# Two transformer layers: four gated attention branches, output projection, squared-ReLU feed-forward

A Trainium2 kernel in Tile, and a series of changes to it. Each change is traced through the code, then its result is given.

The kernel runs `L = 2` layers over `T = 304` token columns with activations held feature-major in SBUF. From the fifth on, each step of `queue` has its 128 x 1024 weight block loaded by DMA four steps ahead and split two steps ahead into `hi` and `lo_t`; the PE then sums three products per block into a PSUM bank of tag `mm`. Generator lanes such as `setup_lane` and `lane_a` advance between the halves of the steps and issue tables, softmax and attention. `Norm` gathers sums and squares, `stats()` turns them into mean and reciprocal deviation, and `fold` and its callers apply them after the projection matmul. Tracked data dependences and the slot counts of each tag order the engines; `behind` adds only issue-order edges.

## The inputs

The reference program's inputs, by name, type and shape:

~~~text
x_prompt: float32 [1, 256, 1024]
x_sample: float32 [1, 32, 1024]
cache_mla_kv: float32 [2, 1, 128, 128]
cache_mla_pe: float32 [2, 1, 128, 32]
cache_sb_k: float32 [2, 1, 128, 4, 64]
cache_sb_v: float32 [2, 1, 128, 4, 64]
cache_diff_k: float32 [2, 1, 128, 4, 2, 32]
cache_diff_v: float32 [2, 1, 128, 4, 64]
cache_dsa_k: float32 [2, 1, 128, 4, 64]
cache_dsa_v: float32 [2, 1, 128, 4, 64]
cache_dsa_kidx: float32 [2, 1, 128, 32]
meta: float32 [16, 1024]
ln_in_g: float32 [1024]
ln_in_b: float32 [1024]
w_in: float32 [2, 1024, 7112]
mla_qnorm_g: float32 [2, 256]
mla_w_uq: float32 [2, 256, 384]
mla_kvnorm_g: float32 [2, 128]
mla_w_uk: float32 [2, 128, 4, 64]
mla_w_uv: float32 [2, 128, 4, 64]
diff_lambda: float32 [2, 4, 32]
diff_subln_g: float32 [2, 64]
rel_bias: float32 [32, 8]
w_br: float32 [2, 4, 256, 1024]
w_out: float32 [2, 1024, 1024]
ln1_g: float32 [2, 1024]
ln1_b: float32 [2, 1024]
w_ff1: float32 [2, 1024, 4096]
b_ff1: float32 [2, 4096]
w_ff2: float32 [2, 4096, 1024]
b_ff2: float32 [2, 1024]
ln2_g: float32 [2, 1024]
ln2_b: float32 [2, 1024]
~~~

## The kernel

This version passes the check below. Parts that the changes do not touch are left out, as marked.

~~~python
import math
from contextlib import ExitStack
import numpy as np
import concourse.bass as bass
import concourse.tile as tile
from concourse import mybir
from concourse._compat import with_exitstack
F32 = mybir.dt.float32
F32R = mybir.dt.float32r
BF16 = mybir.dt.bfloat16
AF = mybir.ActivationFunctionType
OP = mybir.AluOpType
AX = mybir.AxisListType
PSUM = bass.MemoryType.PSUM
L = 2
D = 1024
KT = 8
NM, NP, NS, NPAST = 16, 256, 32, 128
TP = NM + NP
T = TP + NS
KW = TP + NPAST + NS
ALPHA = (2 * L) ** 0.25
RMS_EPS, LN_EPS = 1e-6, 1e-5
NEG = -1e30
TOPK_P, TOPK_S = 64, (NPAST + NS) // 4
RL = 335
RP = RL + 64
CG = [(16 + 64 * c, 80 + 64 * c) for c in range(4)]
PLACE = [0, 1, 3, 2]
C_ID, C_DUP64, C_DUP32, C_BLK, C_CS, C_SEL = 0, 128, 256, 384, 512, 512
C_N = C_CS + 304
P_LN = 16
P_QN, P_KVN, P_SUB, P_L1G, P_L1B, P_F1B, P_F2B, P_L2G, P_L2B, P_N = 0, 2, 3, 4, 12, 20, 52, 60, 68, 76
BLK = {}
for _n, _c in (('misc', 1), ('qi', 2), ('dq', 2), ('dk', 2), ('dv', 2), ('cq', 2), ('ck', 2), ('cv', 2),
               ('bq', 2), ('bk', 2), ('bv', 2), ('acq', 2), ('ackv', 1), ('uq', 1), ('gate', 32),
               ('br', 8), ('out', 8), ('ff1', 32), ('ff2', 32)):
    BLK[_n] = (sum(v[1] for v in BLK.values()), _c)
NCH = sum(v[1] for v in BLK.values())
OUTS = {'y': (D, T), 'ckv': (L, 128, T), 'kpe': (L, 32, T), 'sbk': (L, 256, T), 'sbv': (L, T, 256),
        'dfk': (L, 256, T), 'dfv': (L, T, 256), 'dsk': (L, 256, T), 'dsv': (L, T, 256), 'ki': (L, 32, T)}
@with_exitstack
def trunk(ctx: ExitStack, tc, I, O):
    nc = tc.nc
    PE, ACT, DVE, POOL, SP = nc.tensor, nc.scalar, nc.vector, nc.gpsimd, nc.sync
    ep = lambda *a, **k: ctx.enter_context(tc.tile_pool(*a, **k))
# ... lines 47 to 52 left out
    def bank2(name):
        return ps.tile([128, 2, 512], F32, name=name, tag="at", bufs=2)
    def bank(name):
        return ps.tile([128, 512], F32, name=name, tag="mm", bufs=4)
    def a_tile(shape, name, dt=F32):
        return sb.tile(shape, dt, name=name, tag="a", bufs=8)
    def g_tile(shape, name, dt=F32):
        return sb.tile(shape, dt, name=name, tag="g", bufs=8)
    def o_tile(shape, name, dt=F32):
        return sb.tile(shape, dt, name=name, tag="o", bufs=4)
    def e_tile(shape, name, dt=F32):
        return sb.tile(shape, dt, name=name, tag="e", bufs=7)
    def s_tile(shape, name):
        return sb.tile(shape, F32, name=name, tag="s", bufs=12)
    def behind(inst, first):
        if first is not None:
            tc.add_manual_dep(inst.ins, first.ins.name, mybir.DependencyInfo(
                mybir.DependencyClass.NoSync, mybir.DependencyReason.DATA), reason="issue order")
        return inst
    vec = cst.tile([128, P_LN + L * P_N], F32, name="vec")
    con = cst.tile([128, C_N], F32, name="con")
    rb = g_tile([32, RL + 8], "rb")
    ident = con[:, C_ID:C_ID + 128]
    dup64 = con[:, C_DUP64:C_DUP64 + 128]
    dup32 = con[:, C_DUP32:C_DUP32 + 128]
    blk64 = con[:, C_BLK:C_BLK + 128]
    CS = con[:, C_CS:C_CS + T]
    ones = cst.tile([128, 128], F32, name="ones")
    trir = cst.tile([128, 128], F32R, name="trir")
    DVE.memset(ones, 1.0 / D)
    nones = cst.tile([128, 128], F32R, name="nones")
    DVE.tensor_scalar(nones, ones, -1.0 * D, None, op0=OP.mult)
    negb = cst.tile([128, 512], BF16, name="negb")
    identb = cst.tile([128, 128], BF16, name="identb")
    xh = cst.tile([128, KT, T + 2], F32R, name="xh")
    xl = cst.tile([128, KT, T + 2], F32R, name="xl")
    PT0 = cst.tile([128, 4, TP], F32, name="PT0")
    PT1 = cst.tile([128, 4, 192], F32, name="PT1")
    PT2 = cst.tile([128, 4, 96], F32, name="PT2")
    PTP = cst.tile([128, 4, 32], F32, name="PTP")
    dscr = dr.tile([2, 2, 128, RP + 1], F32, name="dscr")
    bias_c = [[cst.tile([128, 2, w], F32, name=f"bc{b}{c}") for c, (_, w) in enumerate(CG)] for b in range(2)]
    bias_s = [cst.tile([128, NPAST + NS], F32, name=f"bs{b}") for b in range(2)]
    bias_m = [cst.tile([128, NM], F32, name=f"bm{b}") for b in range(2)]
    tabs = {}
    def table(b):
        tab = tabs[b] = g_tile([128, 2, RL], "tab")
        p = bank2("tabp")
        for j in range(2):
            for half in range(2):
                h = 4 * b + PLACE[2 * j + half]
                PE.matmul(p[64 * half:64 * half + 64, j, :RL], rb[:, RL + h:RL + h + 1].to_broadcast([32, 64]),
                          rb[:, 0:RL], start=True, stop=True)
        ACT.activation(tab, p[:, :, :RL], AF.Copy)
    def setup_lane():
        yield
        SP.dma_start(con, I['con'])
        yield
        negf, tri = e_tile([128, 512], "negf"), e_tile([128, 128], "tri")
        SP.dma_start(tri, I['tri'])
        SP.dma_start(negf, I['neg'])
        ACT.activation(negb, negf, AF.Copy)
        ACT.activation(trir, tri, AF.Copy)
        ACT.activation(identb, ident, AF.Copy)
        for b in (1, 0):
            tab = tabs[b]
            base = dscr.offset + b * 2 * 128 * (RP + 1)
            for half in range(2):
                SP.dma_start(bass.AP(tensor=dscr.tensor, offset=base + half * 64 * (RP + 1) + (64 if half == 0 else 0),
                                     ap=[[RP + 1, 64], [128 * (RP + 1), 2], [1, RL]]),
                             tab[64 * half:64 * half + 64])
            yield
            for c in (3, 2, 1, 0):
                q0, w = CG[c]
                SP.dma_start(bias_c[b][c], bass.AP(tensor=dscr.tensor, offset=base + 64 + 271 - q0,
                                                   ap=[[RP, 128], [128 * (RP + 1), 2], [1, w]]))
            for t, w, k in ((bias_s[b], NPAST + NS, 271 - NPAST), (bias_m[b], NM, 271)):
                for j in range(2):
                    SP.dma_start(t[64 * j:64 * j + 64], bass.AP(
                        tensor=dscr.tensor, offset=base + j * 128 * (RP + 1) + 64 + k,
                        ap=[[64 * RP, 2], [RP, 32], [1, w]]))
            yield
    steps = []
    class Step:
        def __init__(self, l, name, i, mm, after=None, now=False, pre=None, mid=None, lo=DVE, hold=0, lag=1, one=None):
            self.l, self.c, self.mm, self.after, self.pre, self.mid = l, BLK[name][0] + i, mm, after, pre, mid
            self.lo, self.hold, self.lag, self.one, self.n = lo, hold, 0 if now else lag, one, 0
    def load(st):
        st.raw = wp.tile([128, 1024], F32, name="raw", tag="raw", bufs=4)
        SP.dma_start(st.raw, I['w'][st.l, st.c])
    def split(st):
        st.hi = wp.tile([128, 1024], F32R, name="whi", tag="whi", bufs=3)
        ACT.activation(st.hi, st.raw, AF.Copy)
        st.lo_t = wp.tile([128, 1024], F32R, name="wlo", tag="wlo", bufs=3)
        st.lo.tensor_tensor(st.lo_t, st.raw, st.hi.bitcast(F32), OP.subtract)
    def mm3(out, st, wcol, mh, ml, start, stop):
        PE.matmul(out, st.hi[:, wcol], mh, start=start, stop=False)
        PE.matmul(out, st.hi[:, wcol], ml, start=False, stop=False)
        PE.matmul(out, st.lo_t[:, wcol], mh, start=False, stop=stop)
    def rsqrt(v, n, out=None):
        y = out if out is not None else e_tile([128, T], "y")[:, :n]
        ACT.activation(y, v, AF.Ln)
        ACT.activation(y, y, AF.Exp, scale=-0.5)
        DVE.scalar_tensor_tensor(v, v, -0.5, y, op0=OP.mult, op1=OP.mult)
        DVE.tensor_tensor(v, v, y, OP.mult)
        rsqrt.last = DVE.scalar_tensor_tensor(y, v, 1.5, y, op0=OP.add, op1=OP.mult)
        return y
    class Norm:
        def __init__(self, r, c0, g, b):
            self.r, self.c0, self.g, self.b = r, c0, g, b
            t = g_tile([128, 2, T], "nsum")
            self.s = [t[:, i] for i in range(2)]
        def rk(self, kt):
            return self.r[kt // 4][:, kt % 4, self.c0:T]
        def part(self, kt, eng, operand=True):
            if operand:
                self.operand_of(kt)
            self.sums(kt, eng, eng)
        def operand_of(self, kt):
            c0, g, r = self.c0, vec[:, self.g + kt:self.g + kt + 1], self.rk(kt)
            if kt == 0:
                for a, sign in ((0, -1.0), (1, 1.0)):
                    gb, h = vec[:, self.g + 8 * a:self.g + 8 * a + 8], xh[:, :, T + a]
                    ACT.activation(h, gb, AF.Copy, scale=sign)
                    DVE.scalar_tensor_tensor(xl[:, :, T + a], gb, sign, h.bitcast(F32), op0=OP.mult, op1=OP.subtract)
            ACT.activation(xh[:, kt, c0:T], r, AF.Copy, scale=g)
            DVE.scalar_tensor_tensor(xl[:, kt, c0:T], r, g, xh[:, kt, c0:T].bitcast(F32),
                                     op0=OP.mult, op1=OP.subtract)
        def sums(self, kt, e2, e1):
            r = self.rk(kt)
            s1, s2 = (s[:, self.c0:] for s in self.s)
            if kt == 0:
                ACT.activation(s2, r, AF.Square)
                e1.tensor_copy(s1, r)
            else:
                sq = e_tile([128, T], "sq")[:, self.c0:]
                ACT.activation(sq, r, AF.Square)
                Norm.last_sum = e1.tensor_tensor(s1, s1, r, OP.add)
                e2.tensor_tensor(s2, s2, sq, OP.add)
        def sums_early(self, kt):
            r, s1 = self.rk(kt), self.s[0]
            if kt == 0:
                self.sq, self.p = [], bank2("st")
            sq = e_tile([128, T], "sq")
            ACT.activation(sq, r, AF.Square)
            self.sq.append(sq)
            if kt == 1:
                DVE.tensor_tensor(s1, self.rk(0), r, OP.add)
            elif kt:
                DVE.tensor_tensor(s1, s1, r, OP.add)
        def square_sum(self, kt):
            PE.matmul(self.p[:, 1, :T], ones, self.sq[kt], start=kt == 0, stop=kt == 7, skip_group_check=True)
        def stats(self):
            c0 = self.c0
            if hasattr(self, 'p'):
                p = self.p
                PE.matmul(p[:, 0, c0:T], ones, self.s[0][:, c0:], start=True, stop=True, skip_group_check=True)
            else:
                p = bank2("st")
                for i in range(2):
                    PE.matmul(p[:, i, c0:T], ones, self.s[i][:, c0:], start=True, stop=True)
            self.mu, self.rs = (s[:, c0:] for s in self.s)
            v, mm = (e_tile([128, T], k)[:, c0:] for k in ("v", "mm"))
            ACT.activation(mm, p[:, 0, c0:T], AF.Square)
            ACT.activation(self.mu, p[:, 0, c0:T], AF.Copy)
            self.first = DVE.scalar_tensor_tensor(v, p[:, 1, c0:T], LN_EPS, mm, op0=OP.add, op1=OP.subtract)
            rsqrt(v, T - c0, out=self.rs)
            self.last = rsqrt.last
        def center(self, kt, eng):
            i = eng.tensor_tensor(self.rk(kt), self.rk(kt), self.mu, OP.subtract)
            if eng is DVE:
                behind(i, self.first if kt < 3 else self.last)
            return i
        def scale(self, kt, eng):
            eng.tensor_tensor(self.rk(kt), self.rk(kt), self.rs, OP.mult)
        def gain(self, kt):
            DVE.scalar_tensor_tensor(self.rk(kt), self.rk(kt), vec[:, self.g + kt:self.g + kt + 1], self.rs,
                                     op0=OP.mult, op1=OP.mult)
        def operand(self, kt):
            b, h = vec[:, self.b + kt:self.b + kt + 1], xh[:, kt, self.c0:T]
            ACT.activation(h, self.rk(kt), AF.Identity, bias=b)
            DVE.scalar_tensor_tensor(xl[:, kt, self.c0:T], self.rk(kt), b, h.bitcast(F32),
                                     op0=OP.add, op1=OP.subtract)
        def fold(self, p, a, scale=1.0, bias=None):
            c0 = self.c0
            gb = s_tile([128, 2], "gb")
            if bias is None:
                DVE.tensor_scalar(gb[:, 1:2], p[:, T + 1:T + 2], scale, None, op0=OP.mult)
            else:
                DVE.tensor_tensor(gb[:, 1:2], p[:, T + 1:T + 2], bias, OP.add)
            u = e_tile([128, T], "u")
            behind(DVE.scalar_tensor_tensor(u[:, a:], self.mu[:, a - c0:], p[:, T:T + 1], p[:, a:T],
                                            op0=OP.mult, op1=OP.add), self.last)
            return u, gb[:, 1:2]
    norm = [None]
    def layer(l):
        c0 = 0 if l == 0 else NM
        pv = P_LN + l * P_N
        pcol = lambda k: vec[:, pv + k:pv + k + 1]
        nm = norm[0]
        R = {}
        done = set()
        lock = [None]
        def add(*a, **k):
            steps.append(Step(l, *a, **k))
            return steps[-1]
        def feat(name, i, after, width, fold=False, **k):
            box = {}
            def one(st, kt, k):
                if st.n == 0:
                    box['p'] = bank("fp")
                w = slice(c0 if width == 'q' else 0, T + 2 if fold else T)
                PE.matmul(box['p'][:, w], (st.lo_t if k == 2 else st.hi)[:, 128 * kt:128 * kt + 128],
                          (xl if k == 1 else xh)[:, kt, w], start=st.n == 0, stop=st.n == 3 * KT - 1)
                st.n += 1
            def mm(st, half):
                for kt in range(4 * half, 4 * half + 4):
                    for k in range(3):
                        one(st, kt, k)
            k['one'] = one
            return add(name, i, mm, lambda st: after(box['p']), **k)
        def q_after(dst, scale, nrm):
            def after(p):
                if nrm is None:
                    ACT.activation(dst()[:, c0:T], p[:, c0:T], AF.Copy, scale=scale)
                else:
                    u, b = nrm.fold(p, c0, scale)
                    DVE.tensor_tensor(u[:, c0:], u[:, c0:], nrm.rs[:, c0 - nrm.c0:], OP.mult)
                    ACT.activation(dst()[:, c0:T], u[:, c0:], AF.Identity, scale=scale, bias=b)
            return after
        def k_after(t, j, out_name, past):
            def after(p):
                k = t()
                ACT.activation(k[:, j, 0:TP], p[:, 0:TP], AF.Copy)
                DVE.tensor_copy(k[:, j, TP + NPAST:KW], p[:, TP:T])
                o = O[out_name][l].rearrange("(j p) t -> p j t", p=128)
                SP.dma_start(o[:, j, 0:TP], k[:, j, 0:TP])
                SP.dma_start(o[:, j, TP:T], k[:, j, TP + NPAST:KW])
            return after
        def v_steps(blk, key, **kw):
            def after(i):
                def f(p):
                    t = R[key, i] = sb.tile([128, T], F32, name="vf", tag="vf", bufs=1)
                    ACT.activation(t, p[:, 0:T], AF.Copy)
                    done.add((key, i))
                return f
            for i in range(2):
                feat(blk, i, after(i), 'k', **kw)
        def lane_v():
            for key, out_name, past in (('VC', 'dfv', 2), ('VD', 'dsv', 0), ('VB', 'sbv', 1)):
                for i in range(2):
# ... lines 304 to 311 left out
                    for ti, t0 in enumerate((0, 128, 176)):
                        PE.transpose(p[:, 128 * ti:128 * ti + 128], t[:, t0:t0 + 128], ident)
                    ACT.activation(vt[:, 0:2, c], p[:, 0:256].rearrange("p (a b) -> p a b", a=2), AF.Copy)
                    DVE.tensor_copy(vt[0:64, 2, c], p[64:128, 256:384])
                o = O[out_name][l]
# ... lines 317 to 321 left out
        GROUPS = [3, 2, 1, 0, 's'] + (['m'] if l == 0 else [])
# ... lines 323 to 338 left out
        def softmax(src, n, w):
            mx = s_tile([128, 2], "mx")
            DVE.tensor_reduce(mx[:, :n], src, axis=AX.X, op=OP.max, negate=True)
            sm = s_tile([128, 2], "sm")
            e = e_tile([128, 2, w], "e")
            for j in range(n):
                ACT.activation(e[:, j], src[:, j], AF.Exp, bias=mx[:, j:j + 1], accum_out=sm[:, j:j + 1])
            rc = s_tile([128, 2], "rc")
            DVE.reciprocal(rc[:, :n], sm[:, :n])
            for j in range(n):
                DVE.tensor_scalar(e[:, j], e[:, j], rc[:, j:j + 1], None, op0=OP.mult)
            return e
        def put_pt(g, e, w):
            p = bank("tp")
            def turn(c, j, k0, kn):
                off = 0 if kn > 64 or k0 == 0 else 64
                PE.transpose(p[0:off + kn, c:c + 128], e[:, j, k0 - off:k0 + kn], ident)
                return p[off:off + kn]
# ... lines 357 to 397 left out
        def av_pt(vt):
            return lambda h: [(vt[:, 0, 64 * h:64 * h + 64], PT0[:, PLACE[h], c0:TP], c0, TP),
                              (vt[:, 1, 64 * h:64 * h + 64], PT1[:, PLACE[h]], 80, TP),
                              (vt[:, 2, 64 * h:64 * h + 64], PT2[:, PLACE[h]], 208, T),
                              (vt[:, 3, 64 * h:64 * h + 64], PTP[:, PLACE[h]], TP, T)]
        def av_pair(p, j, terms):
            tt = [terms(2 * j), terms(2 * j + 1)]
            n = len(tt[0])
            for i in range(n):
                for half in range(2):
                    vv, pp, a, b = tt[half][i]
                    PE.matmul(p[64 * half:64 * half + 64, j, a:b], vv, pp, start=i == 0, stop=True,
                              skip_group_check=True)
        def av(terms):
            po = bank2("av")
            for j in range(2):
                av_pair(po, j, terms)
            return po
        def o_put(key, src):
            o = R[key] = o_tile([128, 2, 2, T], key, F32R)
            ACT.activation(o[:, 0, :, c0:], src, AF.Copy)
            DVE.tensor_tensor(o[:, 1, :, c0:], src, o[:, 0, :, c0:].bitcast(F32), OP.subtract)
            done.add(key)
        def need(*keys):
            while not all(k in done for k in keys):
                yield
        def take(name):
            while lock[0] is not None:
                yield
            lock[0] = name
        def rope(p, scale, a, out):
            DVE.scalar_tensor_tensor(out, p[64:96, a:T], scale, CS[64:96, a:], op0=OP.mult, op1=OP.mult)
            t = e_tile([128, T], "t2")[64:96, a:]
            DVE.scalar_tensor_tensor(t, p[96:128, a:T], scale, CS[96:128, a:], op0=OP.mult, op1=OP.mult)
            POOL.tensor_tensor(out, out, t, OP.add)
        def misc_after(p):
# ... lines 434 to 445 left out
            KPE = R['KPE'] = R['SEL'][:, 864:]
# ... lines 447 to 449 left out
        def lane_d():
# ... lines 451 to 462 left out
            WI = sb.tile([128, 18], F32, name="WI", tag="WI", bufs=1)
# ... lines 464 to 469 left out
            def run_rounds(n):
                for f in rounds[:n]:
                    f()
                del rounds[:n]
# ... lines 474 to 497 left out
            def select(g, acc, w):
# ... lines 499 to 501 left out
                wk = sb.tile([128, 2, w], F32, name="wk", tag="wk", bufs=1)
                ACT.activation(wk[:, 0], p[:, :w], AF.Copy)
                n = (TOPK_S if g == 's' else TOPK_P) // 8
                def rnd(i):
                    def f():
                        m8 = s_tile([128, 8], "m8")
                        DVE.max(m8, wk[:, i % 2])
                        DVE.match_replace(wk[:, 1 - i % 2], in_to_replace=m8, in_values=wk[:, i % 2], imm_value=-3e38)
                        if i == n - 1:
                            sel = sels[g]
                            DVE.tensor_scalar(sel, wk[:, 1 - i % 2], -1e38, NEG, op0=OP.is_gt, op1=OP.mult)
                    return f
                rounds.extend(rnd(i) for i in range(n))
            for g in (3, 2, 1, 0, 's'):
                w = NPAST + NS if g == 's' else CG[g][1]
                acc = sb.tile([128, w], F32, name="acc", tag="acc", bufs=1)
# ... lines 518 to 549 left out
        def lane_c():
# ... lines 551 to 554 left out
            lam = sb.tile([128, 4], F32, name="lam", tag="lam", bufs=1)
# ... lines 556 to 562 left out
            CQ, CK = R['CQ'], R['CK']
# ... lines 564 to 624 left out
        def lane_b():
            yield from need('BK', 'BQ')
            BQ, BK = R['BQ'], R['BK']
            PIECES = ((0, 0, 128, 0, TP, 0), (0, 128, 128, 128, TP, 272), (0, 240, 32, 240, TP, 416),
                      (32, TP + NPAST, 32, TP, T, 448), (0, TP, 128, TP, T, 480))
            aw = []
            for j in range(2):
# ... lines 632 to 641 left out
                for half in range(2):
# ... lines 643 to 648 left out
                    th, tl = hi[:, half], sb.tile([128, 512], F32R, name="tl", tag="tl", bufs=2)
# ... lines 650 to 677 left out
        def ckv_after(p):
            R['lat'] = g_tile([128, 4, T], "lat")
            t = R['ckr'] = R['lat'][:, 0]
            ACT.activation(t, p[:, 0:T], AF.Copy)
            sq = R['cks'] = R['lat'][:, 1]
            ACT.activation(sq, p[:, 0:T], AF.Square)
            done.add('ackv')
        def cq_after(j):
            def after(p):
                if j == 0:
                    R['cq'] = g_tile([128, 2, T], "cq")
                    R['cqs'] = [None, None]
                ACT.activation(R['cq'][:, j, c0:], p[:, c0:T], AF.Copy)
                sq = R['cqs'][j] = R['lat'][:, 2 + j]
                ACT.activation(sq[:, c0:], p[:, c0:T], AF.Square)
                if j == 1:
                    POOL.tensor_tensor(sq[:, c0:], sq[:, c0:], R['cqs'][0][:, c0:], OP.add)
                    done.add('acq')
            return after
        def lane_a0():
# ... lines 698 to 717 left out
            DVE.tensor_scalar(v, pr[:, c0:T], 4.0, RMS_EPS, op0=OP.mult, op1=OP.add)
            rs = rsqrt(v, T - c0)
            cq = R['cq']
            for j in range(2):
                DVE.scalar_tensor_tensor(cq[:, j, c0:], cq[:, j, c0:], pcol(P_QN + j), rs, op0=OP.mult, op1=OP.mult)
            cqr = R['cqr'] = g_tile([128, 2, 2, T], "cqr", F32R)
            ACT.activation(cqr[:, 0, :, c0:], cq[:, :, c0:], AF.Copy)
            DVE.tensor_tensor(cqr[:, 1, :, c0:], cq[:, :, c0:], cqr[:, 0, :, c0:].bitcast(F32), OP.subtract)
            done.add('cqr')
            yield
            yield from need('oD')
            KA = R['KA'] = [a_tile([96, 2, KW], f"KA{i}") for i in range(2)]
# ... lines 730 to 734 left out
            for j in range(2):
                p = bank("kn")
                for half in range(2):
                    h = 2 * j + half
                    PE.matmul(p[64 * half:64 * half + 64, 0:KW], wu[:, 64 * h:64 * h + 64], ckv, start=True, stop=True)
                ACT.activation(KA[j][0:64, 0], p[0:64, 0:KW], AF.Copy)
                DVE.tensor_copy(KA[j][0:64, 1], p[64:128, 0:KW])
                yield
# ... lines 743 to 745 left out
            for k0, p0, kn, i in ((0, 0, 128, 0), (128, 0, 128, 1), (240, 0, 32, 2), (TP + NPAST, 32, 32, 2),
                                  (TP, 0, 128, 3)):
                PE.matmul(p[p0:p0 + kn, i // 2, 256 * (i % 2):256 * (i % 2) + 256], ckv[:, k0:k0 + kn],
                          wu[:, 256:512], start=True, stop=True)
            ACT.activation(vt[:, 0:2], p[:, 0].rearrange("p (a b) -> p a b", a=2), AF.Copy)
            DVE.tensor_copy(vt[0:64, 2], p[0:64, 1, 0:256])
            DVE.tensor_copy(vt[:, 3], p[:, 1, 256:512])
            done.add('VA')
        def lane_a():
            yield from need('QA', 'VA')
            yield from take('A')
            QA, KA, vt = R['QA'], R['KA'], R['VA']
            def front(g):
                src, w = scores(g, lambda h, c: QA[:, h, c], lambda h, c: KA[h // 2][:, h % 2, c])
                return g, softmax(src, src.shape[1], w), w
            yield from pipeline(GROUPS, front)
            po = av(av_pt(vt))
            lock[0] = None
            o_put('oA', po[:, :, c0:T])
        def uq_mm(st, half):
# ... lines 766 to 769 left out
            for h in (0, 1) if half == 0 else (2, 3):
                p = bank("uq")
                for k in range(2):
                    mm3(p[:, c0:T], st, slice(512 * k + 128 * h, 512 * k + 128 * h + 128),
                        cqr[:, 0, k, c0:], cqr[:, 1, k, c0:], k == 0, k == 1)
                ACT.activation(QA[0:64, h, c0:], p[0:64, c0:T], AF.Copy, scale=sc)
                rope(p, sc, c0, QA[64:96, h, c0:])
            if half == 1:
                done.add('QA')
        def d_pre():
            R['DQ'] = a_tile([128, 4, T], "DQ")
            qq = a_tile([128, 4, T], "CBQ")
            R['CQ'], R['BQ'] = qq[:, 0:2], qq[:, 2:4]
        def mark(f, key):
            def after(p):
                f(p)
                done.add(key)
            return after
        qcol = lambda key, j: (lambda: R[key][:, j])
        feat('qi', 0, q_after(qcol('DQ', 2), 1.0, nm), 'q', fold=True, pre=lambda: d_pre(), hold=1,
             lag=1 if l else 2)
        feat('qi', 1, mark(q_after(qcol('DQ', 3), 1.0, nm), 'qi'), 'q', fold=True, mid=(lambda: nm.stats()) if l else None)
        def apply1():
            for kt in range(8):
                nm.center(kt, DVE)
        def apply2():
            for kt in range(8):
                nm.gain(kt)
        feat('dq', 0, q_after(qcol('DQ', 0), 0.125, nm), 'q', fold=True, pre=apply1)
        feat('dq', 1, q_after(qcol('DQ', 1), 0.125, nm), 'q', fold=True, pre=apply2)
        feat('cq', 0, q_after(qcol('CQ', 0), 32.0 ** -0.5, nm), 'q', fold=True)
        feat('cq', 1, mark(q_after(qcol('CQ', 1), 32.0 ** -0.5, nm), 'CQ'), 'q', fold=True)
        feat('bq', 0, q_after(qcol('BQ', 0), 0.125, nm), 'q', fold=True, lo=POOL)
        feat('bq', 1, mark(q_after(qcol('BQ', 1), 0.125, nm), 'BQ'), 'q', fold=True)
        def misc_pre():
            for kt in range(8):
                nm.operand(kt)
            if c0:
                POOL.memset(R['BQ'][:, :, 0:c0], 0.0)
            R['kiT'] = sb.tile([128, KW], F32, name="kiT", tag="ki", bufs=1)
            SP.dma_start(R['kiT'][:, TP:TP + NPAST], I['pki'][l])
            R['DK'] = a_tile([128, 2, KW], "DK")
            SP.dma_start(R['DK'][:, :, TP:TP + NPAST], I['pk'][l, 0])
        feat('misc', 0, misc_after, 'k', pre=misc_pre, hold=2)
        feat('dk', 0, k_after(lambda: R['DK'], 0, 'dsk', 0), 'k', lo=POOL)
        feat('dk', 1, mark(k_after(lambda: R['DK'], 1, 'dsk', 0), 'DK'), 'k', lo=POOL)
        def ck_pre():
            R['CK'] = a_tile([128, 2, KW], "CK")
            SP.dma_start(R['CK'][:, :, TP:TP + NPAST], I['pk'][l, 2])
        feat('ck', 0, k_after(lambda: R['CK'], 0, 'dfk', 2), 'k', pre=ck_pre, lo=POOL)
        feat('ck', 1, mark(k_after(lambda: R['CK'], 1, 'dfk', 2), 'CK'), 'k', lo=POOL)
        v_steps('cv', 'VC', lo=POOL)
        v_steps('dv', 'VD', lo=POOL)
        def bk_pre():
            R['BK'] = a_tile([128, 2, KW], "BK")
            SP.dma_start(R['BK'][:, :, TP:TP + NPAST], I['pk'][l, 1])
        feat('bk', 0, k_after(lambda: R['BK'], 0, 'sbk', 1), 'k', pre=bk_pre, lo=POOL)
        feat('bk', 1, mark(k_after(lambda: R['BK'], 1, 'sbk', 1), 'BK'), 'k', lo=POOL)
        v_steps('bv', 'VB', lo=POOL)
        gates = {}
        def gate_step(n, d, **k):
            def after(p):
                if d % 4 == 0:
                    gates[n, d // 4] = g_tile([128, 4, T], "gt")
                t = gates[n, d // 4][:, :, c0:]
                DVE.tensor_scalar(t[:, d % 4], p[:, c0:T], -80.0, None, op0=OP.max)
                if d % 2:
                    h = t[:, d % 4 - 1:d % 4 + 1]
                    ACT.activation(h, h, AF.Exp, scale=-1.0)
                    ACT.activation(h, h, AF.Ln, bias=1.0)
                    ACT.activation(h, h, AF.Exp, scale=-1.0)
                if d % 4 == 3:
                    done.add(('g', n, d // 4))
            feat('gate', 8 * n + d, after, 'q', **k)
        merged = []
        def br_step(n, i, first=False, last=False):
            def mm(st, half):
# ... lines 847 to 852 left out
                for dd in (0, 1) if half == 0 else (2, 3):
# ... lines 854 to 863 left out
                    if last:
                        h, lo = R['mh', i][:, dd, c0:], R['ml', i][:, dd, c0:]
                        ACT.activation(h, mg, AF.Copy)
                        DVE.tensor_tensor(lo, mg, h.bitcast(F32), OP.subtract)
            add('br', 2 * n + i, mm)
        for d in range(8):
            gate_step(3, d, lo=POOL)
        feat('ackv', 0, ckv_after, 'k', lo=POOL)
        feat('acq', 0, cq_after(0), 'q', lo=POOL)
        feat('acq', 1, cq_after(1), 'q', lo=POOL)
        for d in range(8):
            gate_step(2, d, lo=POOL)
            if d == 5:
                add('uq', 0, uq_mm, lo=POOL)
        for d in range(8):
            gate_step(1, d, lo=POOL)
        for d in range(4):
            gate_step(0, d, lo=POOL)
        br_step(3, 0, first=True)
        br_step(3, 1, first=True)
# ... lines 884 to 896 left out
            def mm(st, half):
                if half == 0:
                    box['p'] = bank("op")
                if d == 0 and half == 0:
                    R['r'] = [a_tile([128, 4, T], "r") for _ in range(2)]
                    n1['n'] = Norm(R['r'], c0, pv + P_L1G, pv + P_L1B)
                for kt in range(4 * half, 4 * half + 4):
                    mm3(box['p'][:, c0:T], st, slice(128 * kt, 128 * kt + 128), R['mh', kt // 4][:, kt % 4, c0:],
                        R['ml', kt // 4][:, kt % 4, c0:], kt == 0, kt == KT - 1)
            def after(st):
                n = n1['n']
                r = n.rk(d)
                DVE.scalar_tensor_tensor(r, xl[:, d, c0:T].bitcast(F32), ALPHA, box['p'][:, c0:T],
                                         op0=OP.mult, op1=OP.add)
                DVE.scalar_tensor_tensor(r, xh[:, d, c0:T].bitcast(F32), ALPHA, r, op0=OP.mult, op1=OP.add)
                n.part(d, DVE if d == 7 else POOL)
            add('out', d, mm, after, now=d == 7, hold=int(d == 0))
        for d in range(8):
            out_step(d)
        hh = lambda part, f: R['ht'][f // 4, part][:, f % 4, c0:]
        def ff1_step(f):
            box = {}
            def mm(st, half):
                if half == 0:
                    box['p'] = bank("f1")
                    if f == 0:
                        R['ht'] = {}
                    if f % 4 == 0:
                        al = o_tile if f < 8 else a_tile if f < 20 else g_tile
                        for part in range(2):
                            R['ht'][f // 4, part] = al([128, 4, T], "ht", F32R)
                for kt in range(4 * half, 4 * half + 4):
                    mm3(box['p'][:, c0:T + 2], st, slice(128 * kt, 128 * kt + 128), xh[:, kt, c0:], xl[:, kt, c0:],
                        kt == 0, kt == KT - 1)
            def after(st):
                n = n1['n']
                u, b = n.fold(box['p'], c0, bias=pcol(P_F1B + f))
                u = u[:, c0:]
                times = POOL.tensor_tensor(u, u, n.rs, OP.mult)
                def rest():
                    ACT.activation(u, u, AF.Relu, bias=b)
                    ACT.activation(u, u, AF.Square)
                    ACT.activation(hh(0, f), u, AF.Copy)
                    DVE.tensor_tensor(hh(1, f), u, hh(0, f).bitcast(F32), OP.subtract)
                later.append(rest)
                if 4 <= f < 20 and f % 2 == 0:
                    d = (f - 4) // 2
                    behind(n.center(d, POOL), times)
                    n.scale(d, POOL)
                    DVE.tensor_scalar(n.rk(d), n.rk(d), R['ag'][:, 0, d:d + 1], R['ag'][:, 1, d:d + 1],
                                      op0=OP.mult, op1=OP.add)
            def mid():
                if f == 1:
                    n1['n'].stats()
            def pre():
                if f == 3:
                    ag = R['ag'] = sb.tile([128, 2, 8], F32, name="ag", tag="ag", bufs=1)
                    DVE.tensor_scalar(ag[:, 0], vec[:, pv + P_L1G:pv + P_L1G + 8], ALPHA, None, op0=OP.mult)
                    DVE.scalar_tensor_tensor(ag[:, 1], vec[:, pv + P_L1B:pv + P_L1B + 8], ALPHA,
                                             vec[:, pv + P_F2B:pv + P_F2B + 8], op0=OP.mult, op1=OP.add)
            add('ff1', f, mm, after, now=f == 31, pre=pre, mid=mid, hold=int(f == 0))
        for f in range(32):
            ff1_step(f)
        def ff2_step(d, cidx):
# ... lines 961 to 972 left out
            def after(st):
                m = n1['m']
                DVE.tensor_tensor(m.rk(d), m.rk(d), R['pp', d][:, c0:T], OP.add)
                if d == 7 and l + 1 == L:
                    m.sq = e_tile([128, T], "sq")[:, c0:]
                    ACT.activation(m.sq, m.rk(7), AF.Square)
                else:
                    m.part(d, DVE if d == 7 else POOL, operand=l + 1 < L)
# ... lines 981 to 986 left out
    def chain(*gens):
        for g in gens:
            yield from g
            yield
# ... lines 991 to 997 left out
    first_of = {}
    n0 = norm[0]
    class Late:
        def __init__(self, l):
            self.l = l
        def __getattr__(self, k):
            return getattr(late[self.l], k)
    late = {0: n0}
    for l in range(L):
        norm[0] = Late(l)
# ... lines 1008 to 1012 left out
    def load_x(kt, eng):
        eng.dma_start(r0[kt // 4][:, kt % 4], xr[:, kt])
    def load_half(st, h, eng):
        if h == 0:
            st.raw = wp.tile([128, 1024], F32, name="raw", tag="raw", bufs=4)
        c = slice(512 * h, 512 * h + 512)
        eng.dma_start(st.raw[:, c], I['w'][st.l, st.c, :, c])
    def split_half(st, h):
        if h == 0:
            st.hi = wp.tile([128, 1024], F32R, name="whi", tag="whi", bufs=3)
            st.lo_t = wp.tile([128, 1024], F32R, name="wlo", tag="wlo", bufs=3)
        c = slice(512 * h, 512 * h + 512)
        ACT.activation(st.hi[:, c], st.raw[:, c], AF.Copy)
        DVE.tensor_tensor(st.lo_t[:, c], st.raw[:, c], st.hi[:, c].bitcast(F32), OP.subtract)
    A, B = queue[:2]
    START = [0, (A, 0), 1, 2, (B, 0), 3, (A, 1), 4, 5, (B, 1), 6, 7]
    order = []
    SP.dma_start(rb, I['tb'])
    ACT.dma_start(vec, I['vec'])
# ... lines 1032 to 1042 left out
    POOL.memset(PT2, 0.0)
    table(1)
    table(0)
    t_of = {}
    for n, a in enumerate(START):
        t_of[a] = n
        if isinstance(a, int):
            n0.operand_of(a)
            n0.sums_early(a)
        else:
            split_half(*a)
    for st in (A, B):
        for kt in range(8):
            for k in range(3):
                order.append((max(t_of[kt], t_of[st, kt // 4]) + (0, 0.3, 0.3)[k], st is B, kt, k, st))
    for kt in range(8):
        order.append((t_of[kt] + 1.2, 2, kt, 0, None))
    order.sort(key=lambda o: o[:4])
    def start(st, half):
        if half == 1:
            for _, _, kt, k, s in order:
                if s:
                    s.one(s, kt, k)
                else:
                    n0.square_sum(kt)
            n0.stats()
    A.mm, B.mm = (lambda st, half: None), start
    active.append(setup_lane())
    def by_block(a, b, half):
        for kt in range(4 * half, 4 * half + 4):
            for st in (a, b):
                for k in range(3):
                    st.one(st, kt, k)
    prev, pending = None, []
    for i, st in enumerate(queue):
        if i in first_of:
            l = first_of[i]
            if l:
                late[l] = norm[0]
            active = active + lanes_of[l]
        if i + 4 < len(queue):
            load(queue[i + 4])
        if i + 2 < len(queue):
            split(queue[i + 2])
        def lane(k):
            for g in active[k::2]:
                try:
                    next(g)
                except StopIteration:
                    dead.append(g)
        dead = []
        if st.pre:
            st.pre()
        both = prev is not None and prev.hold == 2
        lane(0)
# ... lines 1098 to 1103 left out
        lane(1)
        if st.mid:
            st.mid()
        if both:
            by_block(prev, st, 1)
# ... lines 1109 to 1114 left out
        if st.after:
            pending.append((i + st.lag, st))
        while pending and pending[0][0] <= i:
            s = pending.pop(0)[1]
# ... lines 1119 to 1129 left out
    for kt in by_pe[:2]:
        PE.matmul(cen[kt], ident, m.rk(kt), start=True, stop=False, skip_group_check=True)
    for i, last in ((0, m.rk(7)), (1, m.sq)):
        PE.matmul(p[:, i, :n], ones, last, start=False, stop=True, skip_group_check=True)
    mu, m.rs = (s[:, m.c0:] for s in m.s)
    v, mm = (e_tile([128, T], k)[:, m.c0:] for k in ("v", "mm"))
    ACT.activation(mm, p[:, 0, :n], AF.Square)
    DVE.tensor_scalar(mu, p[:, 0, :n], -1.0, None, op0=OP.mult)
    for kt in by_pe:
        if kt not in cen:
            cen[kt] = bank("ct")[:, :n]
            PE.matmul(cen[kt], ident, m.rk(kt), start=True, stop=False, skip_group_check=True)
        PE.matmul(cen[kt], ident, mu, start=False, stop=True, skip_group_check=True)
    first = DVE.scalar_tensor_tensor(v, p[:, 1, :n], LN_EPS, mm, op0=OP.add, op1=OP.subtract)
# ... lines 1144 to 1153 left out
def _t5_bucket(rel):
    n = np.abs(rel)
    nf = np.maximum(n, 1).astype(np.float32)
    large = 8 + (np.log(nf / np.float32(8)) / np.float32(math.log(16.0)) * np.float32(8)).astype(np.int32)
    return np.where(rel > 0, 16, 0) + np.where(n < 8, n, np.minimum(large, 15))
# ... lines 1159 to 1187 left out
def _layout(inp):
# ... lines 1189 to 1197 left out
    W = np.zeros((L, NCH, 128, 1024), np.float32)
    def put(name, i, blk):
        W[:, BLK[name][0] + i] = blk
    def feat(a):
        return a.reshape(L, 8, 128, 128).transpose(0, 2, 1, 3).reshape(L, 128, 1024)
    kpe = off['kpe']
# ... lines 1204 to 1244 left out
def _unpack(r):
    y = r['y'].T
    tr = lambda n: r[n].transpose(0, 2, 1)
    rows = {'ckv': tr('ckv'), 'kpe': tr('kpe'), 'sbk': tr('sbk'), 'sbv': r['sbv'], 'dfk': tr('dfk'),
            'dfv': r['dfv'], 'dsk': tr('dsk'), 'dsv': r['dsv'], 'ki': tr('ki')}
    shp = {'ckv': (128,), 'kpe': (32,), 'sbk': (4, 64), 'sbv': (4, 64), 'dfk': (4, 2, 32), 'dfv': (4, 64),
           'dsk': (4, 64), 'dsv': (4, 64), 'ki': (32,)}
    out = [y[NM:TP][None], y[TP:][None]]
    for a, b in ((0, TP), (TP, T)):
        for n in ('ckv', 'kpe', 'sbk', 'sbv', 'dfk', 'dfv', 'dsk', 'dsv', 'ki'):
            out.append(rows[n][:, a:b].reshape((L, 1, b - a) + shp[n]))
    return tuple(np.ascontiguousarray(o) for o in out)
def kernel(**inputs):
    import concourse.bacc as bacc
    from concourse.bass_utils import run_bass_kernel_spmd
    arrays = _layout(inputs)
    nc = bacc.Bacc("TRN2", target_bir_lowering=False, num_devices=1)
    I = {k: nc.dram_tensor("in_" + k, v.shape, F32, kind="ExternalInput").ap() for k, v in arrays.items()}
    O = {k: nc.dram_tensor("out_" + k, s, F32, kind="ExternalOutput").ap() for k, s in OUTS.items()}
    with tile.TileContext(nc, schedule_with_timeline_sim=True) as tc:
        trunk(tc, I, O)
    r = run_bass_kernel_spmd(nc, [{"in_" + k: v for k, v in arrays.items()}], core_ids=[0])
    return _unpack({k: r.results[0]["out_" + k] for k in OUTS})
~~~

## The check

Each version is built for the chip and then run in the instruction-level simulator with its race detector on. The run must end, and the outputs must be finite and agree with the reference within bounds. A version can fail by a data race (a PSUM bank conflict among them), a semaphore race, a deadlock, NaN or inf, wrong values, a read of memory that it has not written, or a refusal by the build. The simulator fills memory that was never written with NaN and refuses most reads of bytes that still belong to an earlier tile. Tile gives a tile its slot at its first write; tiles of one tag take their slots in the order in which the code first writes them, while other ready work may be reordered; a deadlock over slots is found when the kernel is built.

## Change 1, to the kernel above

~~~diff
--- before.py
+++ after.py
@@ -72,10 +72,12 @@
     vec = cst.tile([128, P_LN + L * P_N], F32, name="vec")
     con = cst.tile([128, C_N], F32, name="con")
     rb = g_tile([32, RL + 8], "rb")
+    negf = e_tile([128, 512], "negf")
     ident = con[:, C_ID:C_ID + 128]
     dup64 = con[:, C_DUP64:C_DUP64 + 128]
     dup32 = con[:, C_DUP32:C_DUP32 + 128]
     blk64 = con[:, C_BLK:C_BLK + 128]
+    tri = e_tile([128, 128], "tri")
     CS = con[:, C_CS:C_CS + T]
     ones = cst.tile([128, 128], F32, name="ones")
     trir = cst.tile([128, 128], F32R, name="trir")
@@ -132,6 +134,9 @@
                         tensor=dscr.tensor, offset=base + j * 128 * (RP + 1) + 64 + k,
                         ap=[[64 * RP, 2], [RP, 32], [1, w]]))
             yield
+        ACT.activation(negb, negf, AF.Copy)
+        ACT.activation(trir, tri, AF.Copy)
+        ACT.activation(identb, ident, AF.Copy)
     steps = []
     class Step:
         def __init__(self, l, name, i, mm, after=None, now=False, pre=None, mid=None, lo=DVE, hold=0, lag=1, one=None):
@@ -222,7 +227,6 @@
             i = eng.tensor_tensor(self.rk(kt), self.rk(kt), self.mu, OP.subtract)
             if eng is DVE:
                 behind(i, self.first if kt < 3 else self.last)
-            return i
         def scale(self, kt, eng):
             eng.tensor_tensor(self.rk(kt), self.rk(kt), self.rs, OP.mult)
         def gain(self, kt):
@@ -788,7 +792,7 @@
         qcol = lambda key, j: (lambda: R[key][:, j])
         feat('qi', 0, q_after(qcol('DQ', 2), 1.0, nm), 'q', fold=True, pre=lambda: d_pre(), hold=1,
              lag=1 if l else 2)
-        feat('qi', 1, mark(q_after(qcol('DQ', 3), 1.0, nm), 'qi'), 'q', fold=True, mid=(lambda: nm.stats()) if l else None)
+        feat('qi', 1, mark(q_after(qcol('DQ', 3), 1.0, nm), 'qi'), 'q', fold=True, mid=lambda: nm.stats())
         def apply1():
             for kt in range(8):
                 nm.center(kt, DVE)
@@ -932,7 +936,7 @@
                 n = n1['n']
                 u, b = n.fold(box['p'], c0, bias=pcol(P_F1B + f))
                 u = u[:, c0:]
-                times = POOL.tensor_tensor(u, u, n.rs, OP.mult)
+                POOL.tensor_tensor(u, u, n.rs, OP.mult)
                 def rest():
                     ACT.activation(u, u, AF.Relu, bias=b)
                     ACT.activation(u, u, AF.Square)
@@ -941,7 +945,7 @@
                 later.append(rest)
                 if 4 <= f < 20 and f % 2 == 0:
                     d = (f - 4) // 2
-                    behind(n.center(d, POOL), times)
+                    n.center(d, POOL)
                     n.scale(d, POOL)
                     DVE.tensor_scalar(n.rk(d), n.rk(d), R['ag'][:, 0, d:d + 1], R['ag'][:, 1, d:d + 1],
                                       op0=OP.mult, op1=OP.add)
@@ -1065,7 +1069,6 @@
                     s.one(s, kt, k)
                 else:
                     n0.square_sum(kt)
-            n0.stats()
     A.mm, B.mm = (lambda st, half: None), start
     active.append(setup_lane())
     def by_block(a, b, half):
~~~

The change adds outer `negf` and `tri` tiles, repeats three constant copies at the end of `setup_lane`, moves layer 0's `stats()` from `start` into the `mid` of `qi`, and drops an issue-order edge. Two things are to be checked: whether every `square_sum` matmul into `p[:, 1]` precedes the `stats()` that reads it, and whether holding `negf` and `tri` until the repeated copies leaves the `e` slots free of a circular wait.

`START` makes eight `sums_early` calls, and each writes one `sq` of tag `e`, `bufs=7`. The readers are the `square_sum` matmuls, which `start` traces under `if half == 1`. `qi` 0 and 1 are the first steps added, so `B` is the step whose `mid` now calls `stats()`. The loop calls `st.mid()` ahead of half 1, as `by_block(prev, st, 1)` below it shows. The read of `p[:, 1, c0:T]` into `v` is therefore traced before all eight writes of `p[:, 1]`, and each write must wait for that read.

The outer `negf` and `tri` get no write: in `trunk` above those names exist only inside `setup_lane`, which still binds its own. That lane first writes its pair in its third turn, behind every `sq`.

The circle lies among the `sq` tiles. Seven fill the seven slots. The eighth needs one back, the first of which comes from `square_sum(0)`. That matmul waits for the instruction writing `v`. `v` is an `e` tile first written after the eighth `sq`, so it waits for that one. Nothing can move.

Verdict: it deadlocks.

Result: the version deadlocked.

~~~text
DeadlockException: Deadlock detected!
Tile ag_10222 (needed by I-10223, InstTensorScalarPtr from kernel.py::958) is waiting for a slot of tag 'ag' (without tag= or offset=, a tile's tag is its name) of pool 'sb' (bufs=1); all of that tag's slots are held by ag_4146.
Tile kiT_6735 (needed by I-6736, InstDMACopy from kernel.py::814) is waiting for a slot of tag 'ki' of pool 'sb' (bufs=1); all of that tag's slots are held by kiT_600.
Tile sq_207 (needed by I-208, InstActivation from kernel.py::202) is waiting for a slot of tag 'e' of pool 'sb' (bufs=7); all of that tag's slots are held by sq_161, sq_169, sq_174, sq_183, sq_190, sq_195, sq_202.
[cut]
~~~

## Change 2, to the kernel above

~~~diff
--- before.py
+++ after.py
@@ -222,7 +222,6 @@
             i = eng.tensor_tensor(self.rk(kt), self.rk(kt), self.mu, OP.subtract)
             if eng is DVE:
                 behind(i, self.first if kt < 3 else self.last)
-            return i
         def scale(self, kt, eng):
             eng.tensor_tensor(self.rk(kt), self.rk(kt), self.rs, OP.mult)
         def gain(self, kt):
@@ -932,7 +931,7 @@
                 n = n1['n']
                 u, b = n.fold(box['p'], c0, bias=pcol(P_F1B + f))
                 u = u[:, c0:]
-                times = POOL.tensor_tensor(u, u, n.rs, OP.mult)
+                POOL.tensor_tensor(u, u, n.rs, OP.mult)
                 def rest():
                     ACT.activation(u, u, AF.Relu, bias=b)
                     ACT.activation(u, u, AF.Square)
@@ -941,7 +940,7 @@
                 later.append(rest)
                 if 4 <= f < 20 and f % 2 == 0:
                     d = (f - 4) // 2
-                    behind(n.center(d, POOL), times)
+                    n.center(d, POOL)
                     n.scale(d, POOL)
                     DVE.tensor_scalar(n.rk(d), n.rk(d), R['ag'][:, 0, d:d + 1], R['ag'][:, 1, d:d + 1],
                                       op0=OP.mult, op1=OP.add)
~~~

The change drops the issue-order edge that placed `n.center(d, POOL)` behind the `POOL.tensor_tensor` on `u` in `ff1_step`, and `center` no longer returns its instruction. Two things are to be checked: whether no remaining caller uses the return value of `center`, and whether the accesses to `n.rk(d)`, `n.mu` and `u` stay ordered by tracked data dependences without that edge.

The printed calls of `center` are `nm.center(kt, DVE)` in `apply1`, a bare statement, and the one in `ff1_step`, which the diff makes a bare statement too. Inside `center`, the DVE branch passes the local `i` to `behind`, and that line stays. The name `times` goes together with its only use. These callers need no return value.

`behind` records a `NoSync` edge, which sets issue order and adds no wait. The POOL multiply rewrites `u` from `u` and `n.rs`; `center` rewrites `n.rk(d)` from itself and `n.mu`. `u` is an `e` tile, `n.rk(d)` a slice of `R['r']`, and `mu` and `rs` are separate halves of `nsum`, so neither instruction writes what the other touches, and either order gives the same values.

The needed orders are data dependences: `stats()` in the `mid` of `f == 1` writes `mu` and `rs` before both; `center`, `scale` and the DVE `tensor_scalar` chain through `n.rk(d)`; `rest` reads `u` after the multiply. `d` takes 0 to 7 once each for `f` = 4 to 18. The edit adds no tile and no wait, so it cannot close a circle over slots.

Verdict: it passes the check.

Result: the version passed the check.

## Change 3, on top of change 2

~~~diff
--- before.py
+++ after.py
@@ -132,6 +132,9 @@
                         tensor=dscr.tensor, offset=base + j * 128 * (RP + 1) + 64 + k,
                         ap=[[64 * RP, 2], [RP, 32], [1, w]]))
             yield
+        ACT.activation(negb, negf, AF.Copy)
+        ACT.activation(trir, tri, AF.Copy)
+        ACT.activation(identb, ident, AF.Copy)
     steps = []
     class Step:
         def __init__(self, l, name, i, mm, after=None, now=False, pre=None, mid=None, lo=DVE, hold=0, lag=1, one=None):
~~~

The change repeats the copies into `negb`, `trir` and `identb` after the last `yield` of `setup_lane`, keeping the first copies. Two things are to be checked: whether the `e` slots of `negf` and `tri`, now read until those copies, can be freed without a circular wait with `e` tiles first written in between, and whether each repeated write is ordered against every reader of `negb`, `trir` and `identb` and stores the same values.

`setup_lane` yields six times and gets one `next(g)` per step. Its third turn, in step 2, first writes `tri` and `negf`; its seventh, in step 6, runs the repeated copies. The pair thus holds two of the seven `e` slots for four steps. After the lanes in steps 2 to 5, the pending `after` calls of `qi` 0, `qi` 1, `dq` 0, `dq` 1 and `cq` 0 each take one `u` in `fold`: five tiles for the five other slots, and `lane_a` and `lane_b` cannot yet be past their `need`. Each `u` is freed by its own `ACT.activation(dst()[:, c0:T], ...)`, which reads neither `negf` nor `tri`. The repeated copies write `cst` tiles and request no `e` slot, so no circle closes.

The second writes of `negb`, `trir` and `identb` are tracked accesses. A reader traced earlier holds the write back, and a reader traced later waits for it. `negf` and `tri` are locals of this lane, written only by its two DMAs, and `ident` is the slice of `con` that the lane loaded in its second turn. The same `AF.Copy` of the same source into the same dtype stores the same bits, so every reader gets the value it had.

Verdict: it passes the check.

Result: the version passed the check.

## Change 4, on top of change 2

~~~diff
--- before.py
+++ after.py
@@ -787,7 +787,7 @@
         qcol = lambda key, j: (lambda: R[key][:, j])
         feat('qi', 0, q_after(qcol('DQ', 2), 1.0, nm), 'q', fold=True, pre=lambda: d_pre(), hold=1,
              lag=1 if l else 2)
-        feat('qi', 1, mark(q_after(qcol('DQ', 3), 1.0, nm), 'qi'), 'q', fold=True, mid=(lambda: nm.stats()) if l else None)
+        feat('qi', 1, mark(q_after(qcol('DQ', 3), 1.0, nm), 'qi'), 'q', fold=True, mid=lambda: nm.stats())
         def apply1():
             for kt in range(8):
                 nm.center(kt, DVE)
@@ -1054,18 +1054,14 @@
         for kt in range(8):
             for k in range(3):
                 order.append((max(t_of[kt], t_of[st, kt // 4]) + (0, 0.3, 0.3)[k], st is B, kt, k, st))
-    for kt in range(8):
-        order.append((t_of[kt] + 1.2, 2, kt, 0, None))
     order.sort(key=lambda o: o[:4])
     def start(st, half):
         if half == 1:
             for _, _, kt, k, s in order:
-                if s:
-                    s.one(s, kt, k)
-                else:
-                    n0.square_sum(kt)
-            n0.stats()
+                s.one(s, kt, k)
     A.mm, B.mm = (lambda st, half: None), start
+    for kt in range(8):
+        n0.sums(kt, DVE, POOL)
     active.append(setup_lane())
     def by_block(a, b, half):
         for kt in range(4 * half, 4 * half + 4):
~~~

The change removes the `square_sum` matmuls from `order`, calls `n0.sums` after the `START` loop, which keeps `sums_early`, and moves layer 0's `stats()` to the `mid` of `qi`. Two things are to be checked: whether the branch that `stats()` takes for `n0` writes `p[:, 1]` before reading it, and whether `self.s[0]` counts each row once with both `sums_early` and `sums` writing it.

`sums_early` still runs in the `START` loop, and at `kt == 0` it sets `self.p = bank2("st")`. In `stats()`, `hasattr(self, 'p')` is therefore true for `n0`. That branch issues one matmul, into `p[:, 0, c0:T]`; `p[:, 1]` was the work of `square_sum`, which nothing in `order` calls any more. The `v` instruction still reads `p[:, 1, c0:T]`. The squares that `n0.sums` gathers in `self.s[1]` go to a matmul only in the branch not taken.

Tag `at` has `bufs=2`, and `table(1)` and `table(0)` have each written a `tabp` there. The `st` tile is the third, so its slot comes from a `tabp`, whose columns 0 to 334 of bank 1 cover the 304 read. The read in `stats()` meets bytes that belong to that earlier tile and is refused; a chip would take table entries for the mean square.

`self.s[0]` is sound: after `sums_early` has summed the rows, `sums(0, DVE, POOL)` overwrites it through `e1.tensor_copy(s1, r)` and seven adds follow, so each row counts once.

Verdict: it reads memory that it has not written, or goes out of bounds.

Result: the version read memory that it had not written, or went out of bounds.

~~~text
RuntimeError: Attempt to read data for psum tensor st_158 (id: 4) accessed memory that's potentially conflicting with
  - tabp_139 (line 54, id: 2)
~~~
